# A change to a kernel

A Trainium2 kernel in Tile. Each change is traced through the code before it is run; then its result is given, and at the end why.

## The inputs

From the reference program:

~~~python
D_MODEL = 1024
BATCH = 1
SEQ = 1024
DEPTH = 1
GRID_W = 64
CTX_LEN = 256
D_HGRN = D_MODEL // 2
HGRN_DIM = 128
HGRN_HEADS = D_HGRN // HGRN_DIM
D_FOURIER = D_MODEL - D_HGRN
FOURIER_DIM = 128
FOURIER_GROUPS = D_FOURIER // FOURIER_DIM
D_MIX = D_HGRN + D_FOURIER
N_HGRN_PROJ = 5
D_IN = N_HGRN_PROJ * D_HGRN + D_FOURIER
D_FF = ((8 * D_MODEL // 3 + 127) // 128) * 128
CHUNK = 64
EPS = 1e-6
kernel_name = "hybrid_hgrn2_fnet_convffn_dit_block"
_first_inputs = setup_inputs
_narrow_inputs = setup_inputs
_drawn_inputs = setup_inputs
def setup_inputs(seed: int = 0) -> dict:
    key = jax.random.key(seed)
    ks = jax.random.split(key, 20)
    nrm = lambda k, shape, s: jax.random.normal(k, shape, jnp.float32) * s
    return {
        "x": nrm(ks[0], (BATCH, SEQ, D_MODEL), 1.0),
        "c": nrm(ks[1], (BATCH, D_MODEL), 1.0),
        "ctx": nrm(ks[2], (BATCH, CTX_LEN, D_MODEL), 1.0),
        "c_ctx": nrm(ks[3], (D_MODEL,), 1.0),
        "w_mod": nrm(ks[4], (DEPTH, D_MODEL, 6 * D_MODEL), 0.5 * D_MODEL ** -0.5),
        "b_mod": nrm(ks[5], (DEPTH, 6 * D_MODEL), 0.01),
        "norm1": 1.0 + nrm(ks[6], (DEPTH, D_MODEL), 0.01),
        "norm2": 1.0 + nrm(ks[7], (DEPTH, D_MODEL), 0.01),
        "w_in": nrm(ks[8], (DEPTH, D_MODEL, D_IN), D_MODEL ** -0.5),
        "lb_fwd": nrm(ks[9], (DEPTH + 1, D_HGRN), 0.5),
        "lb_bwd": nrm(ks[10], (DEPTH + 1, D_HGRN), 0.5),
        "hgrn_norm": 1.0 + nrm(ks[11], (DEPTH, HGRN_DIM), 0.01),
        "w_out": nrm(ks[12], (DEPTH, D_MIX, D_MODEL), D_MIX ** -0.5),
        "w_up": nrm(ks[13], (DEPTH, D_MODEL, 2 * D_FF), D_MODEL ** -0.5),
        "w_dw": nrm(ks[14], (DEPTH, 3, 3, D_FF), 1.0 / 3.0),
        "b_dw": nrm(ks[15], (DEPTH, D_FF), 0.01),
        "w_down": nrm(ks[16], (DEPTH, D_FF, D_MODEL), D_FF ** -0.5),
        "norm_f": 1.0 + nrm(ks[17], (D_MODEL,), 0.01),
    }
def setup_inputs(seed=0):
    import zlib
    import numpy as np
    out = dict(_first_inputs(seed))
    spreads = {}
    factors = {}
    for name, (base, spread) in spreads.items():
        noise = np.random.default_rng([zlib.crc32(name.encode()), seed]).standard_normal(out[name].shape)
        drawn = base * np.exp(spread * noise) if base else spread * noise
        out[name] = __import__('jax').numpy.asarray(drawn.astype(out[name].dtype))
    for name, factor in factors.items():
        out[name] = (out[name] * factor).astype(out[name].dtype)
    return out
def setup_inputs(seed=0):
    out = dict(_narrow_inputs(seed))
    wider = {'ctx': 12.0,
     'c_ctx': 12.0,
     'b_mod': 5.37,
     'norm1': 12.0,
     'norm2': 12.0,
     'lb_fwd': 12.0,
     'lb_bwd': 12.0,
     'hgrn_norm': 12.0,
     'b_dw': 12.0,
     'norm_f': 6.46}
    for name, times in wider.items():
        mean = out[name].mean()
        out[name] = (mean + times * (out[name] - mean)).astype(out[name].dtype)
    return out
def setup_inputs(seed=0):
    import zlib
    import numpy as np
    out = dict(_drawn_inputs(seed))
    spreads = {}
    factors = {'ctx': 8.0, 'lb_fwd': 3.374, 'lb_bwd': 3.408, 'hgrn_norm': 3.027}
    for name, (base, spread) in spreads.items():
        noise = np.random.default_rng([zlib.crc32(name.encode()), seed]).standard_normal(out[name].shape)
        drawn = base * np.exp(spread * noise) if base else spread * noise
        out[name] = __import__('jax').numpy.asarray(drawn.astype(out[name].dtype))
    for name, factor in factors.items():
        out[name] = (out[name] * factor).astype(out[name].dtype)
    return out
~~~

## The kernel

This version passes the check below. Parts that the changes do not touch are left out, as marked.

~~~python
# ... lines 1 to 4 stand in the diff
from concourse import mybir
F32 = mybir.dt.float32
F32R = mybir.dt.float32r
U8 = mybir.dt.uint8
AF = mybir.ActivationFunctionType
ALU = mybir.AluOpType
MUL, ADD, SUB = ALU.mult, ALU.add, ALU.subtract
P = 128
D = 1024
L = 1024
LC = 256
NK = 8
NT = 8
NH = 4
DFF = 2816
NF = DFF // P
CH = 64
NCH = L // CH
EPS = 1e-6
LN_FLOOR = 2.0 ** -63
V_BMOD, V_N1, V_N2, V_NF, V_HG, V_LB, V_BDW, V_WDW, V_C = 0, 48, 56, 64, 72, 73, 89, 111, 309
NV = 325
class Kern:
    def __init__(self, tc, pools, ins, out):
        self.tc, self.nc = tc, tc.nc
        self.sb, self.ps = pools
        self.I, self.out = ins, out
        self.n = 0
    def tile(self, shape, dt, tag):
        self.n += 1
        return self.sb[tag].tile(list(shape), dt, tag=tag, name=f"{tag}{self.n}")
    def pg(self, dt=F32, tag="pg", shape=(P, 1024)):
        return self.tile(shape, dt, tag)
    def sm(self, w, name):
        self.n += 1
# ... lines 40 to 56 stand in the diff
    def mm3(self, outs, steps):
        n = len(steps)
        for k, ((ah, al), bs) in enumerate(steps):
            for j, (a, w) in enumerate(((ah, 0), (ah, 1), (al, 0))):
                for o, b in zip(outs, bs):
                    self.mm(o, a, b[w], start=(k == 0 and j == 0), stop=(k == n - 1 and j == 2))
    def rsqrt_mean(self, ss, w, scale, name):
        nc = self.nc
        s, r, t = self.sm(w, name + "s"), self.sm(w, name + "r"), self.sm(w, name + "t")
        nc.vector.tensor_scalar(s, ss, scale, EPS, op0=MUL, op1=ADD)
# ... lines 67 to 70 left out
        nc.vector.scalar_tensor_tensor(r, t, 1.5, r, op0=ADD, op1=MUL)
        return r
    def token_rstd(self, ssacc, ntt, name, ptag="m"):
        pt = self.pst(ptag)
        for j in range(ntt):
            self.mm(pt[:, j * P:(j + 1) * P], ssacc[:, j * P:(j + 1) * P], self.ones)
        col = pt[:, :ntt * P].rearrange("p (j q) -> p j q", q=P)[:, :, 0]
        return self.rsqrt_mean(col, ntt, 1.0 / D, name)
    def row_bcast(self, r, ntt, pt, off=0):
        dg = self.pg(F32, "zt")
        dv = dg[:, :ntt * P].rearrange("p (j q) -> p j q", q=P)
        self.nc.vector.tensor_tensor(
            dv, self.ident.unsqueeze(1).to_broadcast([P, ntt, P]),
            r.unsqueeze(2).to_broadcast([P, ntt, P]), op=MUL)
        for j in range(ntt):
            self.mm(pt[:, off + j * P:off + (j + 1) * P], self.ones, dv[:, j, :])
    def modulated(self, src, a, sh, rbc, hi, lo):
        nc = self.nc
        w = src.shape[-1]
        tmp = self.pg(F32, "zt")[:, :w]
        nc.vector.scalar_tensor_tensor(tmp, src, a, rbc, op0=MUL, op1=MUL)
        nc.scalar.activation(hi, tmp, AF.Identity, bias=sh)
        nc.vector.scalar_tensor_tensor(lo, tmp, sh, hi.bitcast(F32), op0=ADD, op1=SUB)
    def consts(self):
        nc, I = self.nc, self.I
        c = self.sb["cst"]
        self.vec = c.tile([P, NV], F32, tag="vec", name="vec")
# ... lines 98 to 111 stand in the diff
        nc.vector.memset(self.mscan.rearrange("p (c j) -> p c j", j=CH)[:, :, 32:33], 0)
        v = self.vec
        self.silu_c = c.tile([P, 16], F32, tag="silu", name="silu_c")
        nc.scalar.activation(self.silu_c, v[:, V_C:V_C + 16], AF.Silu)
        self.b1 = c.tile([P, 16], F32, tag="b1", name="b1")
# ... lines 117 to 123 stand in the diff
        self.oml = c.tile([P, 2, 4], F32, tag="oml", name="oml")
        mx = c.tile([P, 2, 4], F32, tag="lbmx", name="lbmx")
        e0 = c.tile([P, 2, 4], F32, tag="lbe0", name="lbe0")
        e1 = c.tile([P, 2, 4], F32, tag="lbe1", name="lbe1")
        nc.vector.tensor_tensor(mx, lbv[:, :, 0], lbv[:, :, 1], op=ALU.max)
        nc.vector.tensor_tensor(e0, lbv[:, :, 0], mx, op=SUB)
        nc.vector.tensor_tensor(e1, lbv[:, :, 1], mx, op=SUB)
        nc.scalar.activation(e0, e0, AF.Exp)
        nc.scalar.activation(e1, e1, AF.Exp)
        nc.vector.tensor_tensor(mx, e0, e1, op=ADD)
        nc.vector.reciprocal(mx, mx)
        nc.vector.tensor_tensor(self.lb, e0, mx, op=MUL)
        nc.vector.tensor_tensor(self.oml, e1, mx, op=MUL)
        nc.vector.tensor_scalar(self.lb, self.lb, LN_FLOOR, None, op0=ALU.max)
        z = lambda n: c.tile([P, 512], F32, tag=n, name=n)
        self.sTB = [z("sTB0")]
# ... lines 140 to 181 stand in the diff
            if part == 2:
                t = self.sm(4, "mp")
                nc.vector.tensor_tensor(t, col, self.b1[:, 8 + o:12 + o], op=ADD)
                nc.vector.tensor_tensor(self.a2[:, o:o + 4], t, v[:, V_N2 + o:V_N2 + o + 4], op=MUL)
            else:
                dst = (self.gt1, self.sh2, None, self.gt2)[part]
                nc.vector.tensor_tensor(dst[:, o:o + 4], col, b, op=ADD)
# ... lines 189 to 194 stand in the diff
            self.load(x, I["xT"][kt])
            if kt == 0:
                self.consts()
            xs.append(x)
            sq = self.pg(F32, "zt")
            nc.scalar.activation(sq, x, AF.Square)
            if kt == 0:
# ... lines 202 to 207 stand in the diff
            nc.vector.tensor_copy(r[:, 4 * half:4 * half + 4], rr)
        pt = self.pst("g")
        self.row_bcast(r, 8, pt)
        rbc = self.pg()
        nc.scalar.copy(rbc, pt)
        self.hT = []
        self.v = None
        self.wzi = []
        zps = [self.pst("g"), self.pst("g")]
        zouts = [zps[i // 2][:, (i % 2) * 512:(i % 2 + 1) * 512] for i in range(4)]
# ... lines 218 to 234 stand in the diff
        for n, o in enumerate(zouts):
            self.zi_evac(o, n)
        for n in range(nfirst, NT):
            o = self.pst("m")
            for kt in range(NK):
                self.zi_step(o, self.hT[kt], n, kt)
            self.zi_evac(o, n)
    def zi_step(self, o, h, n, kt):
        wh, wl = self.wzi[kt // 2]
        q = slice((kt % 2) * 512, (kt % 2 + 1) * 512)
        t = slice(n * P, (n + 1) * P)
        self.mm(o, h[0][:, t], wh[:, q], start=(kt == 0), stop=False)
        self.mm(o, h[0][:, t], wl[:, q], start=False, stop=False)
        self.mm(o, h[1][:, t], wh[:, q], start=False, stop=(kt == NK - 1))
    def zi_evac(self, o, n):
        for h in range(NH):
            self.nc.scalar.copy(self.v[h][:, n * P:(n + 1) * P], o[:, h * P:(h + 1) * P])
    def start_ctx(self):
        nc, I = self.nc, self.I
        cs, sqs = [], []
        for i in range(2):
            x = self.pg()
            self.load(x, I["ctxT"][i])
            sq = self.pg(F32, "zt")
            nc.scalar.activation(sq, x, AF.Square)
            cs.append(x)
            sqs.append(sq)
        nc.vector.tensor_tensor(sqs[0], sqs[0], sqs[1], op=ADD)
        nc.vector.tensor_tensor(sqs[0][:, :512], sqs[0][:, :512], sqs[0][:, 512:], op=ADD)
        nc.vector.tensor_tensor(sqs[0][:, :256], sqs[0][:, :256], sqs[0][:, 256:512], op=ADD)
        r = self.token_rstd(sqs[0][:, :256], 2, "cx")
        pt = self.pst("m")
        self.row_bcast(r, 2, pt)
        rbc = self.tile([P, 256], F32, "acc")
        nc.scalar.copy(rbc, pt[:, :256])
# ... lines 270 to 279 stand in the diff
            o = self.pst("m")
# ... lines 281 to 288 stand in the diff
            w = slice(kt * P, (kt + 1) * P)
            steps.append(((hi[:, w], lo[:, w]),
# ... lines 291 to 297 stand in the diff
            q = slice(kt * P, (kt + 1) * P)
            steps.append(((w[0][:, q], w[1][:, q]), [self.hc[kt]]))
        self.mm3([out], steps)
    def head_gemm(self, h):
# ... lines 302 to 317 stand in the diff
        return g
    def hgrn(self, h, g):
        nc = self.nc
# ... lines 321 to 401 stand in the diff
            fc, wc = flip(cx[:, 0:256], d), flip(cx[:, 512:768], d)
            V.memset(wc[:, 255:256], 1.0)
            V.tensor_tensor_scan(wc[:, 0:255][:, ::-1], fc[:, 1:256][:, ::-1],
                                 self.ones[:, 0:1].to_broadcast([P, 255]), 1.0, op0=MUL, op1=MUL)
            V.scalar_tensor_tensor(cx[:, 256:512], cx[:, 256:512], oml[d], cx[:, 512:768], op0=MUL, op1=MUL)
# ... lines 407 to 436 stand in the diff
            po = self.pst("m")
# ... lines 438 to 445 stand in the diff
                sq = self.tile([P, P], F32, "sq")
                nc.scalar.activation(sq, o[:, blk(n)], AF.Square,
                                     accum_out=self.ssq[:, h * NT + n:h * NT + n + 1])
    def proj_nat(self, src, evac):
        for piece in range(2):
            ws = [self.wload(src[piece, i]) for i in range(2)]
            for half in range(2):
                pt = self.pst("g")
                for i in range(4):
                    n = 4 * half + i
                    t = slice(n * P, (n + 1) * P)
                    steps = []
                    for kt in range(NK):
                        q = slice((kt % 4) * 256, (kt % 4 + 1) * 256)
                        wh, wl = ws[kt // 4]
                        steps.append(((self.hT[kt][0][:, t], self.hT[kt][1][:, t]), [(wh[:, q], wl[:, q])]))
# ... lines 462 to 468 stand in the diff
                self.nc.scalar.copy(u[:, :, piece * 256:(piece + 1) * 256],
                                    pt[:, j * 512:(j + 1) * 512].rearrange("p (n c) -> p n c", n=2))
        self.proj_nat(self.I["wzu"], evac)
    def fnet(self):
        nc, V = self.nc, self.nc.vector
        U = self.U
        C = math.sqrt(0.5)
        s01, s23, d01, d23 = (self.pg() for _ in range(4))
        for o, a, b, op in ((s01, U[0], U[2], ADD), (s23, U[1], U[3], ADD), (d01, U[0], U[2], SUB), (d23, U[1], U[3], SUB)):
            V.tensor_tensor(o, a, b, op=op)
        lo, hi = slice(0, 512), slice(512, 1024)
        e02, o13, p02, p13 = (self.pg() for _ in range(4))
        V.tensor_tensor(e02, s01, s23, op=ADD)
        V.tensor_tensor(o13[:, lo], s01[:, lo], s23[:, lo], op=SUB)
        V.tensor_tensor(o13[:, hi], s23[:, hi], s01[:, hi], op=SUB)
# ... lines 484 to 493 left out
        G = [(g04[:, lo], None), (g1[:, lo], g1[:, hi]), (o13[:, lo], o13[:, hi]), (g3[:, lo], g3[:, hi]), (g04[:, hi], None)]
# ... lines 495 to 498 left out
        cc, sc, nsc = chan[:, 512:640], chan[:, 640:768], chan[:, 768:896]
        for g in range(4):
            gc = slice(g * P, (g + 1) * P)
            X = self.pg()
            X4 = self.tile([P, 256], F32, "acc")
            for pr in range(3):
                pt = self.pst("m")
                rs = (0, 1) if pr == 0 else ((2, 3) if pr == 1 else (4,))
                for i, r in enumerate(rs):
                    t = tw[r // 2][:, (r % 2) * 384:(r % 2 + 1) * 384] if r < 4 else tw[2][:, 0:384]
                    re, im = G[r]
                    o = pt[:, i * 256:(i + 1) * 256]
                    self.mm(o, re[:, gc], t[:, 128:384], start=True, stop=im is None)
                    if im is not None:
                        self.mm(o, im[:, gc], t[:, 0:256], start=False, stop=True)
                if pr < 2:
                    nc.scalar.copy(X.rearrange("p (c r m) -> p r c m", c=2, r=4)[:, 2 * pr:2 * pr + 2],
                                   pt.rearrange("p (r c m) -> p r c m", r=2, c=2))
# ... lines 517 to 523 stand in the diff
                    self.mm(pt, cc, re, start=True, stop=False)
                    self.mm(pt, sc, im, start=False, stop=True)
                else:
                    self.mm(pt[:, 0:128], cc, X4[:, 0:128], start=True, stop=False)
                    self.mm(pt[:, 0:128], sc, X4[:, 128:256], start=False, stop=True)
                    self.mm(pt[:, 128:512], cc, re[:, 128:512][:, ::-1], start=True, stop=False)
                    self.mm(pt[:, 128:512], nsc, im[:, 128:512][:, ::-1], start=False, stop=True)
                pv = pt.rearrange("p (r m) -> p r m", r=4)
                yv = lambda y: y.rearrange("p (m r) -> p r m", r=8)[:, 4 * half:4 * half + 4]
                nc.scalar.copy(yv(yh), pv)
                V.tensor_tensor(yv(yl), pv, yv(yh).bitcast(F32), op=SUB)
            self.y[NH + g] = (yh, yl)
# ... lines 536 to 541 left out
    def gate(self):
        nc, V = self.nc, self.nc.vector
        r = self.rsqrt_mean(self.ssq, 32, 1.0 / P, "ro")
        gn = self.vec[:, V_HG:V_HG + 1]
        for h in range(NH):
# ... lines 547 to 551 left out
            yh, yl = self.pg(F32R), self.pg(F32R)
# ... lines 553 to 561 left out
    def out_proj(self):
        nc, V, I = self.nc, self.nc.vector, self.I
        self.x1 = [self.pg() for _ in range(NK)]
        order = [4, 5, 6, 7, 0, 1, 2, 3]
        h2 = None
        for half in range(2):
            s = slice(half * 512, (half + 1) * 512)
            ssacc = None
            for d in range(NK):
                if half == 0:
                    self.load(self.x1[d], I["xT"][d])
                wh, wl = self.wload(I["wo"][d])
# ... lines 574 to 580 left out
                sq = self.pg(F32, "zt")
                nc.scalar.activation(sq[:, :512], self.x1[d][:, s], AF.Square)
                if d == 0:
                    ssacc = sq
                else:
                    V.tensor_tensor(ssacc[:, :512], ssacc[:, :512], sq[:, :512], op=ADD)
            r = self.token_rstd(ssacc[:, :512], 4, "n2", "c")
            pt = self.pst("c")
            self.row_bcast(r, 4, pt)
            if h2 is None:
                h2 = self.h2 = [{} for _ in range(NK)]
            for d in range(NK):
                if d % 2 == 0:
                    hh, hl = self.pg(F32R), self.pg(F32R)
                q = slice((d % 2) * 512, (d % 2 + 1) * 512)
                h2[d][half] = (hh[:, q], hl[:, q])
                self.modulated(self.x1[d][:, s], self.a2[:, d:d + 1], self.sh2[:, d:d + 1], pt, *h2[d][half])
# ... lines 598 to 605 stand in the diff
            nc.scalar.activation(cv, pa, AF.Identity, bias=v[:, V_BDW + ff:V_BDW + ff + 1], scale=w9(4))
            a3, c3 = a.rearrange("p (r c) -> p r c", c=64), cv.rearrange("p (r c) -> p r c", c=64)
            for dr in (-1, 0, 1):
                for dc in (-1, 0, 1):
                    if dr == 0 and dc == 0:
                        continue
                    ro, co = slice(max(0, -dr), 16 - max(0, dr)), slice(max(0, -dc), 64 - max(0, dc))
                    ri, ci = slice(max(0, dr), 16 + min(0, dr)), slice(max(0, dc), 64 + min(0, dc))
# ... lines 614 to 624 stand in the diff
                units = [(d, half) for half in range(2) for d in range(NK)]
                ssacc = None
                for d, half in units:
                    s = slice(half * 512, (half + 1) * 512)
                    pt = self.pst("m")
# ... lines 630 to 633 left out
                    V.scalar_tensor_tensor(x[:, s], pt, self.gt2[:, d:d + 1], x[:, s], op0=MUL, op1=ADD)
                    if last:
                        ssacc = self.final(d, half, ssacc)
                pend = []
    def final(self, d, half, ssacc):
        nc, V = self.nc, self.nc.vector
        s = slice(half * 512, (half + 1) * 512)
        x = self.x1[d]
        sq = self.pg(F32, "zt")
        nc.scalar.activation(sq[:, :512], x[:, s], AF.Square)
        nc.scalar.activation(x[:, s], x[:, s], AF.Copy, scale=self.vec[:, V_NF + d:V_NF + d + 1])
        if d == 0:
            ssacc = sq
        else:
# ... lines 648 to 654 stand in the diff
            pt = self.pst("g")
            for j in range(NK):
                nc.tensor.transpose(pt[:, j * P:(j + 1) * P], self.x1[j][:, t], self.ident)
            ob = self.pg(F32, "wr")
            nc.scalar.activation(ob, pt, AF.Copy, scale=r[:, i:i + 1])
            self.load(self.out[n], ob)
        return ssacc
    def run(self):
        self.o, self.y = {}, {}
        self.start()
        self.start_ctx()
        self.n += 1
        self.ssq = self.sb["cst"].tile([P, 32], F32, tag="ssq", name="ssq")
# ... lines 668 to 694 stand in the diff
        ang = 2 * np.pi * ((p * (8 * m + r)) % L) / L
        blk = np.concatenate([np.sin(ang), np.cos(ang), -np.sin(ang)], axis=1)
        i, o = (r // 2, (r % 2) * 384) if r < 4 else (2, 0)
        dft[i, :, o:o + 384] = blk
    ang = 2 * np.pi * ((p * m) % P) / P
    sc = 1.0 / math.sqrt(L * P)
    dft[2, :, 512:896] = np.concatenate([np.cos(ang), np.sin(ang), -np.sin(ang)], axis=1) * sc
    c["dft"] = dft.astype(np.float32)
    return c
def lay_out(x, c, ctx, c_ctx, w_mod, b_mod, norm1, norm2, w_in, lb_fwd, lb_bwd,
            hgrn_norm, w_out, w_up, w_dw, b_dw, w_down, norm_f):
    A = np.ascontiguousarray
    w_mod, w_in, w_out, w_up, w_down = w_mod[0], w_in[0], w_out[0], w_up[0], w_down[0]
    col = lambda v: np.asarray(v).reshape(-1, P).T
    vec = np.concatenate([
# ... lines 710 to 717 left out
    nat = lambda a: win[:, :, a:a + 512].reshape(2, 4, P, 2, 256).transpose(3, 0, 2, 1, 4).reshape(2, 2, P, 1024)
# ... lines 719 to 724 left out
        "wT": np.stack([ctile(4 + i) for i in range(8)] + [ctile(i) for i in range(4)]),
# ... lines 726 to 749 left out
~~~

## The check

Each version is built for the chip and then run in the instruction-level simulator with its race detector on. The run must end, and the outputs must be finite and agree with the reference within bounds. A version can fail by a data race, a semaphore race, a deadlock, NaN or inf, wrong values, a read of memory that it has not written, or a refusal by the build. The simulator fills memory that was never written with NaN and refuses most reads of bytes that still belong to an earlier tile. Tile gives a tile its slot at its first write; tiles of one tag take their slots in the order in which the code first writes them, while other ready work may be reordered; a deadlock over slots is found when the kernel is built. The race detector takes semaphore waits and drains, with what follows from them, as order. Queue order serves between TensorE's matmuls and transposes, except in the row-tile case below; on another engine it does not order a compute instruction's write after an earlier compute instruction's read, whatever the distance. It also counts as data races, when nothing orders them, two engines on one PSUM bank and 32-partition quadrant, reads included; two matmuls from different row tiles of one tiling mode into one bank and quadrant; and two Pool instructions in which different Q7 cores both read or both write the same 16 partitions, the cores being counted from each operand's start partition. A wait on an engine's compute instruction covers its earlier compute instructions. Most reads of SBUF or PSUM bytes last written under another tensor's name are refused, padding included.

## Change 1, to the kernel above

~~~diff
--- before.py
+++ after.py
@@ -1,4 +1,5 @@
 import math
+from contextlib import ExitStack
 import numpy as np
 import concourse.bass as bass
 import concourse.tile as tile
@@ -40,17 +41,18 @@
         return self.sb["sm"].tile([P, w], F32, tag=name, name=f"{name}_{self.n}")
     def pst(self, tag):
         self.n += 1
-        return self.ps[tag].tile([P, 1024 if tag == "g" else 512], F32, tag=tag, name=f"ps{tag}{self.n}")
+        return self.ps["ps" + tag].tile([P, 1024 if tag == "g" else 512], F32, tag=tag, name=f"ps{tag}{self.n}")
     def load(self, dst, src):
         self.nc.sync.dma_start(dst, src)
     def split(self, raw, hi, lo):
         self.nc.scalar.copy(hi, raw)
         self.nc.vector.tensor_tensor(lo, raw, hi.bitcast(F32), op=SUB)
-    def wload(self, src):
-        raw = self.pg(F32, "wr")
-        self.load(raw, src)
-        hi, lo = self.pg(F32R, "wh"), self.pg(F32R, "wl")
-        self.split(raw, hi, lo)
+    def wload(self, src, th="wh", tl="wl"):
+        with self.tc.high_priority():
+            raw = self.pg(F32, "wr")
+            self.load(raw, src)
+            hi, lo = self.pg(F32R, th), self.pg(F32R, tl)
+            self.split(raw, hi, lo)
         return hi, lo
     def mm(self, out, lhsT, rhs, start=True, stop=True):
         self.nc.tensor.matmul(out, lhsT, rhs, start=start, stop=stop)
@@ -98,14 +100,15 @@
         self.load(self.vec, I["vec"])
         self.ident = c.tile([P, P], F32, tag="ident", name="ident")
         self.load(self.ident, I["square"][:, 0:P])
-        mk = self.tile([P, 3 * P], F32, "zt")
-        self.load(mk, I["square"][:, P:4 * P])
+        mk = self.tile([P, 4 * P], F32, "zt")
+        self.load(mk, I["square"][:, P:5 * P])
         self.ones = c.tile([P, P], F32, tag="ones", name="ones")
         nc.vector.memset(self.ones, 1.0)
-        self.maskF = c.tile([P, P], U8, tag="maskF", name="maskF")
+        self.maskX = c.tile([P, P], U8, tag="maskX", name="maskX")
+        self.maskL = c.tile([P, P], U8, tag="maskL", name="maskL")
+        self.maskA = c.tile([P, P], U8, tag="maskA", name="maskA")
         self.maskB = c.tile([P, P], U8, tag="maskB", name="maskB")
-        self.maskX = c.tile([P, P], U8, tag="maskX", name="maskX")
-        for i, m in enumerate((self.maskF, self.maskB, self.maskX)):
+        for i, m in enumerate((self.maskX, self.maskL, self.maskA, self.maskB)):
             nc.vector.tensor_copy(m, mk[:, i * P:(i + 1) * P])
         self.mscan = c.tile([P, L], U8, tag="mscan", name="mscan")
         nc.vector.memset(self.mscan, 1)
@@ -117,7 +120,7 @@
         nc.vector.tensor_scalar(self.b1[:, 0:8], v[:, V_BMOD + 8:V_BMOD + 16], 1.0, None, op0=ADD)
         nc.vector.tensor_scalar(self.b1[:, 8:16], v[:, V_BMOD + 32:V_BMOD + 40], 1.0, None, op0=ADD)
         mk = lambda n: c.tile([P, 8], F32, tag=n, name=n)
-        self.sh1, self.a1, self.sh1c, self.a1c = mk("sh1"), mk("a1"), mk("sh1c"), mk("a1c")
+        self.sh, self.a = (c.tile([P, 2, 8], F32, tag=n, name=n) for n in ("sh1", "a1"))
         self.gt1, self.sh2, self.a2, self.gt2 = mk("gt1"), mk("sh2"), mk("a2"), mk("gt2")
         lbv = v[:, V_LB:V_LB + 16].rearrange("p (d r h) -> p d r h", d=2, r=2)
         self.lb = c.tile([P, 2, 4], F32, tag="lb", name="lb")
@@ -140,42 +143,44 @@
         self.sTF = [z("sTF0")]
         for t in self.sTB + self.sTF:
             nc.vector.memset(t, 0.0)
-    def mod_pair(self, ft, which):
+    def mod_pair(self, ft):
         nc, v = self.nc, self.vec
-        acc = self.tile([P, 256], F32, "acc")
+        sc = self.silu_c.rearrange("p (w k) -> p k w", w=2)
+        pr = self.pst("c")
         for half in range(2):
-            w = self.pg(F32, "wr")
-            self.load(w, self.I["wm1"][ft, half])
-            wv = w.rearrange("p (k q) -> p k q", q=256)
+            w = self.wm1.pop(0)
             for k in range(4):
-                kt = 4 * half + k
-                s = self.silu_c[:, which * 8 + kt:which * 8 + kt + 1]
-                if kt == 0:
-                    nc.vector.tensor_scalar(acc, wv[:, k, :], s, None, op0=MUL)
-                else:
-                    nc.vector.scalar_tensor_tensor(acc, wv[:, k, :], s, acc, op0=MUL, op1=ADD)
-        pt = self.pst("c")
-        self.mm(pt[:, 0:P], acc[:, 0:P], self.ones)
-        self.mm(pt[:, P:2 * P], acc[:, P:2 * P], self.ones)
-        sh, a = (self.sh1, self.a1) if which == 0 else (self.sh1c, self.a1c)
-        nc.vector.tensor_scalar(sh[:, ft:ft + 1], pt[:, 0:1], v[:, V_BMOD + ft:V_BMOD + ft + 1], None, op0=ADD)
-        nc.vector.scalar_tensor_tensor(a[:, ft:ft + 1], pt[:, P:P + 1], self.b1[:, ft:ft + 1],
-                                       v[:, V_N1 + ft:V_N1 + ft + 1], op0=ADD, op1=MUL)
+                self.mm(pr[0:2, 0:256], sc[:, 4 * half + k, :], w[:, k * 256:(k + 1) * 256],
+                        start=(half == 0 and k == 0), stop=(half == 1 and k == 3))
+        row = self.tile([P, 256], F32, "acc")
+        nc.vector.tensor_copy(row[0:2, :], pr[0:2, 0:256])
+        pt = self.pst("m")
+        self.mm(pt[:, 0:P], row[0:2, 0:P], self.ident[0:2, :])
+        self.mm(pt[:, P:2 * P], row[0:2, P:2 * P], self.ident[0:2, :])
+        nc.vector.tensor_scalar(self.sh[:, :, ft], pt[:, 0:2], v[:, V_BMOD + ft:V_BMOD + ft + 1], None, op0=ADD)
+        nc.vector.tensor_scalar(self.a[:, :, ft], pt[:, P:P + 2], self.b1[:, ft:ft + 1],
+                                v[:, V_N1 + ft:V_N1 + ft + 1], op0=ADD, op1=MUL)
+    def mod_load(self, ft):
+        if ft < NK:
+            for half in range(2):
+                w = self.pg()
+                self.load(w, self.I["wm1"][ft, half])
+                self.wm1.append(w)
     def mod_part(self, part):
         nc, v = self.nc, self.vec
-        acc = self.pg(F32, "ma")
-        for kt in range(NK):
-            w = self.pg(F32, "wm")
-            self.load(w, self.I["wm2"][part, kt])
-            s = self.silu_c[:, kt:kt + 1]
-            if kt == 0:
-                nc.vector.tensor_scalar(acc, w, s, None, op0=MUL)
-            else:
-                nc.vector.scalar_tensor_tensor(acc, w, s, acc, op0=MUL, op1=ADD)
         for half in range(2):
+            acc = self.tile([P, 512], F32, "ma")
+            for kt in range(NK):
+                w = self.tile([P, 512], F32, "wm")
+                self.load(w, self.I["wm2"][part, kt, :, half * 512:(half + 1) * 512])
+                s = self.silu_c[:, kt:kt + 1]
+                if kt == 0:
+                    nc.vector.tensor_scalar(acc, w, s, None, op0=MUL)
+                else:
+                    nc.vector.scalar_tensor_tensor(acc, w, s, acc, op0=MUL, op1=ADD)
             pt = self.pst("c")
             for j in range(4):
-                self.mm(pt[:, j * P:(j + 1) * P], acc[:, (4 * half + j) * P:(4 * half + j + 1) * P], self.ones)
+                self.mm(pt[:, j * P:(j + 1) * P], acc[:, j * P:(j + 1) * P], self.ones)
             col = pt.rearrange("p (j q) -> p j q", q=P)[:, :, 0]
             o = 4 * half
             b = v[:, V_BMOD + 8 * (part + 2) + o:V_BMOD + 8 * (part + 2) + o + 4]
@@ -189,6 +194,7 @@
     def start(self):
         nc, I = self.nc, self.I
         xs = []
+        self.wm1 = []
         ssacc = None
         for kt in range(NK):
             x = self.pg()
@@ -202,6 +208,8 @@
                 ssacc = sq
             else:
                 nc.vector.tensor_tensor(ssacc, ssacc, sq, op=ADD)
+        self.mod_load(0)
+        self.mod_load(1)
         r = self.sm(8, "rx")
         for half in range(2):
             rr = self.token_rstd(ssacc[:, half * 512:(half + 1) * 512], 4, f"x{half}")
@@ -218,17 +226,24 @@
         zm = self.pst("m")
         zouts.append(zm[:, :])
         nfirst = len(zouts)
+        def load_zi(i):
+            raw = self.pg(F32, "wr")
+            self.load(raw, I["wzi"][i])
+            hi, lo = self.pg(F32R), self.pg(F32R)
+            self.split(raw, hi, lo)
+            self.wzi.append((hi, lo))
+        load_zi(0)
+        self.mod_load(2)
+        self.mod_pair(0)
         for kt in range(NK):
-            self.mod_pair(kt, 0)
-            if kt % 2 == 0:
-                raw = self.pg(F32, "wr")
-                self.load(raw, I["wzi"][kt // 2])
-                hi, lo = self.pg(F32R), self.pg(F32R)
-                self.split(raw, hi, lo)
-                self.wzi.append((hi, lo))
+            self.mod_load(kt + 3)
+            if kt % 2 == 1 and kt < NK - 1:
+                load_zi((kt + 1) // 2)
             hh, hl = self.pg(F32R), self.pg(F32R)
-            self.modulated(xs[kt], self.a1[:, kt:kt + 1], self.sh1[:, kt:kt + 1], rbc, hh, hl)
+            self.modulated(xs[kt], self.a[:, 0, kt:kt + 1], self.sh[:, 0, kt:kt + 1], rbc, hh, hl)
             self.hT.append((hh, hl))
+            if kt + 1 < NK:
+                self.mod_pair(kt + 1)
             for n, o in enumerate(zouts):
                 self.zi_step(o, self.hT[kt], n, kt)
         self.v = [self.pg() for _ in range(NH)]
@@ -270,10 +285,9 @@
         hh, hl = [self.pg(F32R) for _ in range(2)], [self.pg(F32R) for _ in range(2)]
         self.hc = []
         for kt in range(NK):
-            self.mod_pair(kt, 1)
             q = slice((kt % 4) * 256, (kt % 4 + 1) * 256)
             hi, lo = hh[kt // 4][:, q], hl[kt // 4][:, q]
-            self.modulated(cs[kt // 4][:, q], self.a1c[:, kt:kt + 1], self.sh1c[:, kt:kt + 1], rbc, hi, lo)
+            self.modulated(cs[kt // 4][:, q], self.a[:, 1, kt:kt + 1], self.sh[:, 1, kt:kt + 1], rbc, hi, lo)
             self.hc.append((hi, lo))
         self.vc = self.pg()
         for n in range(2):
@@ -281,8 +295,8 @@
             for kt in range(NK):
                 self.zi_step(o, self.hc[kt], n, kt)
             nc.scalar.copy(self.vc[:, n * 512:(n + 1) * 512], o)
-    def proj_T(self, src, h, width=L):
-        hi, lo = self.wload(src)
+    def proj_T(self, w, h):
+        hi, lo = w
         pt = self.pst("g")
         steps = []
         for kt in range(NK):
@@ -291,7 +305,7 @@
                           [h[kt][0], h[kt][1]] if isinstance(h[kt], dict) else
                           [(h[kt][0][:, s], h[kt][1][:, s]) for s in (slice(0, 512), slice(512, 1024))]))
         self.mm3([pt[:, 0:512], pt[:, 512:1024]], steps)
-        return pt, (hi, lo)
+        return pt
     def proj_ctx(self, out, w):
         steps = []
         for kt in range(NK):
@@ -302,16 +316,17 @@
         nc = self.nc
         g = {}
         g["q"] = self.pg(F32, "zt")
-        pt, _ = self.proj_T(self.I["wT"][8 + h], self.hT)
+        pt = self.proj_T(self.wload(self.I["wT"][8 + h]), self.hT)
         nc.scalar.activation(g["q"], pt, AF.Silu)
         for d in range(2):
-            pt, w = self.proj_T(self.I["wT"][4 * d + h], self.hT)
+            w = self.wload(self.I["wT"][4 * d + h])
+            pt = self.proj_T(w, self.hT)
             sg, sgm = self.pg(F32, "zt"), self.pg(F32, "zt")
             nc.scalar.activation(sg, pt, AF.Sigmoid)
             nc.scalar.activation(sgm, pt, AF.Sigmoid, scale=-1.0)
             pc = self.pst("c")
             self.proj_ctx(pc[:, :256], w)
-            cx = self.pg(F32, "cx")
+            cx = self.tile([P, 768], F32, f"cx{d}")
             nc.scalar.activation(cx[:, 0:256], pc[:, :256], AF.Sigmoid)
             nc.scalar.activation(cx[:, 256:512], pc[:, :256], AF.Sigmoid, scale=-1.0)
             g[d] = (sg, sgm, cx)
@@ -321,81 +336,34 @@
         V = nc.vector
         flip = lambda ap, d: ap if d == 0 else ap[:, ::-1]
         chunks = lambda ap, d: flip(ap, d).rearrange("p (c j) -> p c j", j=CH)
-        bc = lambda ap, w=CH: ap.unsqueeze(2).to_broadcast([P, ap.shape[1], w])
+        blk = lambda n: slice(n * P, (n + 1) * P)
         q = g["q"]
+        v = self.v[h]
         lbs = [self.lb[:, d, h:h + 1] for d in range(2)]
         oml = [self.oml[:, d, h:h + 1] for d in range(2)]
         st = [{}, {}]
         for d in range(2):
-            sg, sgm, cx = g[d]
-            V.tensor_scalar(sg, sg, oml[d], lbs[d], op0=MUL, op1=ADD)
+            V.tensor_scalar(g[d][0], g[d][0], oml[d], lbs[d], op0=MUL, op1=ADD)
         for d in range(2):
             lf = st[d]["lf"] = self.pg()
             nc.scalar.activation(lf, g[d][0], AF.Ln)
         for d in range(2):
-            dd = st[d]["d"] = self.pg()
-            L3, D3 = chunks(st[d]["lf"], d), chunks(dd, d)
-            V.tensor_tensor_scan(flip(dd, d), flip(st[d]["lf"], d), self.mscan, 0.0, op0=ADD, op1=MUL)
-            T = self.sm(16, f"T{d}")
-            V.tensor_tensor(T, D3[:, :, 31], L3[:, :, 32], op=ADD)
-            V.tensor_tensor(D3[:, :, 0:32], D3[:, :, 0:32], bc(T, 32), op=SUB)
+            lf = st[d]["lf"]
+            L3 = chunks(lf, d)
+            T = self.sm(16, "T")
+            V.tensor_copy(T, L3[:, :, 32])
+            V.tensor_tensor_scan(flip(lf, d), flip(lf, d), self.mscan, 0.0, op0=ADD, op1=MUL)
+            V.tensor_tensor(T, T, L3[:, :, 31], op=ADD)
+            V.tensor_tensor(L3[:, :, 0:32], L3[:, :, 0:32], T.unsqueeze(2).to_broadcast([P, NCH, 32]), op=SUB)
+        K4, Q4 = self.pg(F32, "k8", (P, 2112)), self.pg(F32, "k8", (P, 2112))
+        cut = lambda t: t.rearrange("p (u a j) -> p a u j", u=2, j=32)
+        views = lambda t: [cut(t[:, 0:2112])[:, 0:32:2], cut(t[:, 32:2016])[:, 0:31:2][:, :, ::-1]]
+        kv, qv = views(K4), views(Q4)
+        kS, kB, qB, qS = K4[:, 0:1024], K4[:, 1024:2048], Q4[:, 0:1024], Q4[:, 1024:2048]
+        nat = lambda t: t.rearrange("p (c u j) -> p c u j", u=2, j=32)
         for d in range(2):
-            nc.scalar.activation(st[d]["lf"], st[d]["d"], AF.Exp, scale=-1.0)
-            nc.scalar.activation(st[d]["d"], st[d]["d"], AF.Exp)
-        kx, qx = self.pg(), self.pg()
-        for d in range(2):
-            s = st[d]
-            f, sgm, _ = g[d]
-            E2, E1 = s["lf"], s["d"]
-            f3, E13, E23 = chunks(f, d), chunks(E1, d), chunks(E2, d)
-            A, Z = self.sm(16, f"A{d}"), self.sm(16, f"Z{d}")
-            ZA, AZ = self.sm(8, f"ZA{d}"), self.sm(8, f"AZ{d}")
-            G = s["G"] = self.sm(8, f"G{d}")
-            V.tensor_tensor(A, f3[:, :, 0], E23[:, :, 0], op=MUL)
-            V.tensor_copy(Z, E13[:, :, 63])
-            A2, Z2 = A.rearrange("p (n b) -> p n b", b=2), Z.rearrange("p (n b) -> p n b", b=2)
-            V.tensor_tensor(ZA, Z2[:, :, 0], A2[:, :, 0], op=MUL)
-            V.tensor_tensor(AZ, A2[:, :, 1], Z2[:, :, 1], op=MUL)
-            V.tensor_tensor(G, ZA, AZ, op=MUL)
-            V.scalar_tensor_tensor(E2, sgm, oml[d], E2, op0=MUL, op1=MUL)
-            V.tensor_tensor(E1, q, E1, op=MUL)
-            pair = lambda t: flip(t, d).rearrange("p (n b j) -> p n b j", b=2, j=CH)
-            k4, q4, kx4, qx4 = pair(E2), pair(E1), pair(kx), pair(qx)
-            V.tensor_tensor(kx4[:, :, 0], k4[:, :, 0], bc(Z2[:, :, 0]), op=MUL)
-            V.tensor_tensor(qx4[:, :, 1], q4[:, :, 1], bc(A2[:, :, 1]), op=MUL)
-            s["f"] = (k4, q4, kx4, qx4, A2, Z2, ZA, AZ)
-            s["kt"], s["qt"] = E2, E1
-            kz = s["kz"] = self.pg()
-            kz3 = chunks(kz, d)
-            V.memset(kz3[:, :, 32:64], 0.0)
-            V.tensor_copy(kz3[:, :, 0:32], chunks(E2, d)[:, :, 0:32])
-        v = self.v[h]
-        sT = self.pg()
-        blk = lambda n: slice(n * P, (n + 1) * P)
-        for half in range(2):
-            pf, px, pb = self.pst("m"), self.pst("m"), self.pst("m")
-            for i in range(4):
-                t = blk(4 * half + i)
-                self.mm(px[:, blk(i)], kx[:, t], qx[:, t])
-                hv = lambda ap, w: ap.rearrange("p (b u j) -> p b u j", u=2, j=32)[:, :, w]
-                for d, o in ((0, pf[:, blk(i)]), (1, pb[:, blk(i)])):
-                    qt = st[d]["qt"][:, t]
-                    self.mm(hv(o, d), st[d]["kz"][:, t], hv(qt, d))
-                    self.mm(hv(o, 1 - d), st[d]["kt"][:, t], hv(qt, 1 - d))
-            sTF, sTB = self.sTF[half % len(self.sTF)], self.sTB[half % len(self.sTB)]
-            four = lambda t: t.rearrange("p (n q) -> p n q", q=P)
-            mb = lambda m: m.unsqueeze(1).to_broadcast([P, 4, P])
-            V.copy_predicated(four(sTF), mb(self.maskF), four(pf))
-            V.copy_predicated(four(sTF), mb(self.maskX), four(px))
-            V.copy_predicated(four(sTB), mb(self.maskB), four(pb))
-            V.tensor_tensor(sT[:, half * 512:(half + 1) * 512], sTF, sTB, op=ADD)
-        for d in range(2):
-            k4, q4, kx4, qx4, A2, Z2, ZA, AZ = st[d]["f"]
-            V.tensor_tensor(k4[:, :, 0], kx4[:, :, 0], bc(AZ), op=MUL)
-            V.tensor_tensor(k4[:, :, 1], k4[:, :, 1], bc(Z2[:, :, 1]), op=MUL)
-            V.tensor_tensor(q4[:, :, 0], q4[:, :, 0], bc(A2[:, :, 0]), op=MUL)
-            V.tensor_tensor(q4[:, :, 1], qx4[:, :, 1], bc(ZA), op=MUL)
-            st[d]["k2"], st[d]["q2"] = st[d]["kt"], st[d]["qt"]
+            nc.scalar.activation(kv[d], nat(st[d]["lf"]), AF.Exp, scale=-1.0)
+            nc.scalar.activation(qv[d], nat(st[d]["lf"]), AF.Exp)
         for d in range(2):
             cx = g[d][2]
             V.tensor_scalar(cx[:, 0:256], cx[:, 0:256], oml[d], lbs[d], op0=MUL, op1=ADD)
@@ -407,30 +375,81 @@
             pt = self.pst("m")
             for j in range(2):
                 nc.tensor.transpose(pt[:, j * P:(j + 1) * P], cx[:, 256 + j * P:256 + (j + 1) * P], self.ident)
-            nc.scalar.copy(cx[:, 768:1024], pt[:, 0:256])
+            nc.scalar.copy(cx[:, 0:256], pt[:, 0:256])
             for j in range(2):
-                self.mm(pt[:, 256:384], cx[:, 768 + j * P:768 + (j + 1) * P],
+                self.mm(pt[:, 256:384], cx[:, j * P:(j + 1) * P],
                         self.vc[:, j * 512 + h * P:j * 512 + (h + 1) * P], start=(j == 0), stop=(j == 1))
-            S = st[d]["S"] = self.pg()
-            nc.scalar.copy(S[:, 0:P], pt[:, 256:384])
+            s0 = st[d]["s0"] = self.tile([P, P], F32, f"s0{d}")
+            nc.scalar.copy(s0, pt[:, 256:384])
+        kx, qx = self.pg(), self.pg()
+        pair = lambda t: t.rearrange("p (n b u j) -> p n b u j", b=2, u=2, j=32)
+        chunk = lambda view, b: view.rearrange("p (n b) u j -> p n b u j", b=2)[:, :, b]
+        bc = lambda ap: ap.unsqueeze(2).unsqueeze(3).to_broadcast([P, NT, 2, 32])
         for d in range(2):
             s = st[d]
-            nat = lambda n: blk(n if d == 0 else NT - 1 - n)
-            kn = self.pg()
-            k2, S = s["k2"], s["S"]
+            f = g[d][0]
+            c0, c1 = (0, 1) if d == 0 else (1, 0)
+            A, Z = self.sm(16, f"A{d}"), self.sm(16, f"Z{d}")
+            ZA, AZ = self.sm(8, f"ZA{d}"), self.sm(8, f"AZ{d}")
+            G = s["G"] = self.sm(8, f"G{d}")
+            f3 = f.rearrange("p (c j) -> p c j", j=CH)
+            V.tensor_tensor(A, f3[:, :, 0 if d == 0 else 63],
+                            kv[d][:, :, d, 31 * d], op=MUL)
+            V.tensor_copy(Z, qv[d][:, :, 1 - d, 31 * (1 - d)])
+            A2, Z2 = A.rearrange("p (n b) -> p n b", b=2), Z.rearrange("p (n b) -> p n b", b=2)
+            V.tensor_tensor(ZA, Z2[:, :, c0], A2[:, :, c0], op=MUL)
+            V.tensor_tensor(AZ, A2[:, :, c1], Z2[:, :, c1], op=MUL)
+            V.tensor_tensor(G, ZA, AZ, op=MUL)
+            for u in range(2):
+                V.scalar_tensor_tensor(kv[d][:, :, u], nat(g[d][1])[:, :, u], oml[d], kv[d][:, :, u], op0=MUL, op1=MUL)
+            V.tensor_tensor(qv[d], nat(q), qv[d], op=MUL)
+            s["f"] = (c0, c1, A2, Z2, ZA, AZ)
+            V.tensor_tensor(pair(kx)[:, :, c0], chunk(kv[d], c0), bc(Z2[:, :, c0]), op=MUL)
+            V.tensor_tensor(pair(qx)[:, :, c1], chunk(qv[d], c1), bc(A2[:, :, c1]), op=MUL)
+        sT = self.pg()
+        for half in range(2):
+            sTF, sTB = self.sTF[half % len(self.sTF)], self.sTB[half % len(self.sTB)]
+            four = lambda t: t.rearrange("p (n q) -> p n q", q=P)
+            ns = [4 * half + i for i in range(4)]
+            for mask, dst, ops in (
+                    (self.maskX, sTF, [(kx[:, blk(n)], qx[:, blk(n)]) for n in ns]),
+                    (self.maskL, sTF, [(kS[:, blk(n)], qS[:, blk(n)]) for n in ns]),
+                    (self.maskA, sTF, [(kS[:, blk(n)], qB[:, blk(n)]) for n in ns]),
+                    (self.maskB, sTB, [(kB[:, blk(n)], qS[:, blk(n)]) for n in ns])):
+                pt = self.pst("m")
+                for i, (a, b) in enumerate(ops):
+                    self.mm(pt[:, blk(i)], a, b)
+                V.copy_predicated(four(dst), mask.unsqueeze(1).to_broadcast([P, 4, P]), four(pt))
+            V.tensor_tensor(sT[:, half * 512:(half + 1) * 512], sTF, sTB, op=ADD)
+        for d in (1, 0):
+            c0, c1, A2, Z2, ZA, AZ = st[d]["f"]
+            k2 = st[d]["k2"] = self.pg() if d else kx
+            V.tensor_tensor(pair(k2)[:, :, c0], pair(kx)[:, :, c0], bc(AZ), op=MUL)
+            V.tensor_tensor(pair(k2)[:, :, c1], chunk(kv[d], c1), bc(Z2[:, :, c1]), op=MUL)
+        for d in (1, 0):
+            c0, c1, A2, Z2, ZA, AZ = st[d]["f"]
+            q2 = st[d]["q2"] = self.pg() if d else qx
+            V.tensor_tensor(pair(q2)[:, :, c1], pair(qx)[:, :, c1], bc(ZA), op=MUL)
+            V.tensor_tensor(pair(q2)[:, :, c0], chunk(qv[d], c0), bc(A2[:, :, c0]), op=MUL)
+        S8, N8 = self.pg(F32, "k8", (P, 2112)), self.pg(F32, "k8", (P, 2112))
+        for d in range(2):
+            s = st[d]
+            tok = lambda n: n if d == 0 else NT - 1 - n
+            kn, S = N8[:, d * 1024:(d + 1) * 1024], S8[:, d * 1024:(d + 1) * 1024]
+            s["S"] = [s["s0"]] + [S[:, blk(n)] for n in range(7)]
             for half in range(2):
                 cnt = 4 if half == 0 else 3
                 pt = self.pst("m")
                 for i in range(cnt):
-                    nc.tensor.transpose(pt[:, blk(i)], k2[:, nat(4 * half + i)], self.ident)
+                    nc.tensor.transpose(pt[:, blk(i)], s["k2"][:, blk(tok(4 * half + i))], self.ident)
                 nc.scalar.copy(kn[:, half * 512:half * 512 + cnt * P], pt[:, :cnt * P])
                 pu = self.pst("m")
                 for i in range(cnt):
                     n = 4 * half + i
-                    self.mm(pu[:, blk(i)], kn[:, blk(n)], v[:, nat(n)])
+                    self.mm(pu[:, blk(i)], kn[:, blk(n)], v[:, blk(tok(n))])
                 for i in range(cnt):
                     n = 4 * half + i
-                    V.scalar_tensor_tensor(S[:, blk(n + 1)], S[:, blk(n)], s["G"][:, n:n + 1], pu[:, blk(i)],
+                    V.scalar_tensor_tensor(s["S"][n + 1], s["S"][n], s["G"][:, tok(n):tok(n) + 1], pu[:, blk(i)],
                                            op0=MUL, op1=ADD)
         o = self.o[h] = self.pg()
         for half in range(2):
@@ -438,8 +457,8 @@
             for i in range(4):
                 n = 4 * half + i
                 self.mm(po[:, blk(i)], sT[:, blk(n)], v[:, blk(n)], start=True, stop=False)
-                self.mm(po[:, blk(i)], st[0]["q2"][:, blk(n)], st[0]["S"][:, blk(n)], start=False, stop=False)
-                self.mm(po[:, blk(i)], st[1]["q2"][:, blk(n)], st[1]["S"][:, blk(NT - 1 - n)], start=False, stop=True)
+                self.mm(po[:, blk(i)], st[0]["q2"][:, blk(n)], st[0]["S"][n], start=False, stop=False)
+                self.mm(po[:, blk(i)], st[1]["q2"][:, blk(n)], st[1]["S"][NT - 1 - n], start=False, stop=True)
             nc.scalar.copy(o[:, half * 512:(half + 1) * 512], po)
             for i in range(4):
                 n = 4 * half + i
@@ -462,7 +481,7 @@
                     self.mm3([pt[:, i * 256:(i + 1) * 256]], steps)
                 evac(piece, half, pt)
     def fnet_proj(self):
-        self.U = [self.pg() for _ in range(4)]
+        self.U = [self.pg(F32, "zt") for _ in range(4)]
         def evac(piece, half, pt):
             for j in range(2):
                 u = self.U[2 * half + j].rearrange("p (n c) -> p n c", n=2)
@@ -517,7 +536,11 @@
                 else:
                     nc.scalar.copy(X4, pt[:, 0:256])
             re, im = X[:, 0:512], X[:, 512:1024]
-            yh, yl = self.pg(F32R), self.pg(F32R)
+            if g < 2:
+                y8 = self.pg(F32R, "k8", (P, 2048))
+                yh, yl = y8[:, :1024], y8[:, 1024:]
+            else:
+                yh, yl = self.pg(F32R), self.pg(F32R)
             for half in range(2):
                 pt = self.pst("m")
                 if half == 0:
@@ -598,8 +621,12 @@
     def ffn(self, GROUP=2):
         nc, V, I, v = self.nc, self.nc.vector, self.I, self.vec
         pend = []
+        nxt = [self.wload(I["wup"][0, j]) for j in range(2)]
         for ff in range(NF):
-            pa, _ = self.proj_T(I["wup"][ff, 0], self.h2)
+            cur = nxt
+            pa = self.proj_T(cur[0], self.h2)
+            if ff + 1 < NF:
+                nxt = [self.wload(I["wup"][ff + 1, j]) for j in range(2)]
             a, cv = self.pg(F32, "zt"), self.pg(F32, "zt")
             w9 = lambda t: v[:, V_WDW + ff * 9 + t:V_WDW + ff * 9 + t + 1]
             nc.scalar.copy(a, pa)
@@ -614,11 +641,12 @@
                     V.scalar_tensor_tensor(c3[:, ro, co], a3[:, ri, ci], w9((dr + 1) * 3 + dc + 1), c3[:, ro, co],
                                            op0=MUL, op1=ADD)
             nc.scalar.activation(cv, cv, AF.Gelu_apprx_tanh)
-            pu, _ = self.proj_T(I["wup"][ff, 1], self.h2)
+            pu = self.proj_T(cur[1], self.h2)
             V.tensor_tensor(cv, cv, pu, op=MUL)
-            gh, gl = self.pg(F32R), self.pg(F32R)
+            gt = "gx" if ff % 2 else "pg"
+            gh, gl = self.pg(F32R, gt), self.pg(F32R, gt)
             self.split(cv, gh, gl)
-            wd = self.wload(I["wd"][ff])
+            wd = self.wload(I["wd"][ff], "wd", "wd")
             pend.append((wd, (gh, gl)))
             if len(pend) == GROUP or ff == NF - 1:
                 last = ff == NF - 1
@@ -648,7 +676,7 @@
             V.tensor_tensor(ssacc[:, :512], ssacc[:, :512], sq[:, :512], op=ADD)
         if d < NK - 1:
             return ssacc
-        r = self.token_rstd(ssacc[:, :512], 4, "nf", "c")
+        r = self.token_rstd(ssacc[:, :512], 4, "nf")
         for i in range(4):
             n = 4 * half + i
             t = slice(n * P, (n + 1) * P)
@@ -668,27 +696,42 @@
         for h in range(NH):
             g = self.head_gemm(h)
             self.hgrn(h, g)
-            self.mod_part(h)
         self.fnet_proj()
+        self.mod_part(0)
         self.fnet()
         self.gate_proj()
+        self.mod_part(2)
         self.gate()
+        self.mod_part(1)
         self.out_proj()
+        self.mod_part(3)
+        self.phase("ffn")
         self.ffn()
-BUFS = dict(pg=34, zt=5, cx=1, wr=2, wh=2, wl=2, wm=1, ma=1, acc=2, sq=2, sm=2, cst=1)
-PSB = dict(g=2, m=3, c=1)
-def body(tc, ins, out, stop=None):
-    from contextlib import ExitStack
-    with ExitStack() as st:
-        sb = {k: st.enter_context(tc.tile_pool(name=k, bufs=b)) for k, b in BUFS.items()}
-        ps = {k: st.enter_context(tc.tile_pool(name="ps" + k, bufs=b, space=bass.MemoryType.PSUM)) for k, b in PSB.items()}
-        k = Kern(tc, (sb, ps), ins, out)
+BUFS = dict(cst=1, sm=2, pg=30, wr=2, wh=2, wl=2)
+PHASES = {
+    "mix": (dict(zt=5, cx0=1, cx1=1, s00=1, s01=1, wm=2, ma=1, acc=2, sq=1, k8=2), dict(m=3, c=1)),
+    "ffn": (dict(zt=4, wd=4, gx=4), dict(m=4)),
+}
+def body(tc, ins, out):
+    with ExitStack() as st, ExitStack() as inner:
+        opened = lambda s, bufs, **kw: {
+            k: s.enter_context(tc.tile_pool(name=k, bufs=b, **kw)) for k, b in bufs.items()}
+        sb = opened(st, BUFS)
+        k = Kern(tc, (sb, opened(st, {"psg": 2}, space=bass.MemoryType.PSUM)), ins, out)
+        def phase(name):
+            inner.close()
+            a, b = PHASES[name]
+            k.sb.update(opened(inner, a))
+            k.ps.update(opened(inner, {"ps" + t: n for t, n in b.items()}, space=bass.MemoryType.PSUM))
+        k.phase = phase
+        phase("mix")
         k.run()
-    return k
 def shape_constants():
     s, t = np.arange(P)[:, None], np.arange(P)[None, :]
-    same = (s // CH) == (t // CH)
-    c = {"square": np.concatenate([s == t, same & (s <= t), same & (s >= t), ~same], axis=1).astype(np.float32)}
+    same, near, first = s // 64 == t // 64, s // 32 == t // 32, t % 64 < 32
+    le, ge = near & (s <= t), near & (s >= t)
+    c = {"square": np.concatenate([s == t, ~same, same & ~near, np.where(first, le, ge), np.where(first, ge, le)],
+                                  axis=1).astype(np.float32)}
     dft = np.zeros((3, P, 1024), np.float64)
     p, m = np.arange(P)[:, None], np.arange(P)[None, :]
     for r in range(5):
~~~

### Trace

1. Hunks in order.
 - Import of `ExitStack`; `pst` looks up `self.ps["ps" + tag]`; `wload` gains tags `th`, `tl` and `high_priority`.
 - `consts`: `square` is read as 4 mask blocks; `maskX/L/A/B` are U8 [128,128]; `self.sh` and `self.a` are [P,2,8].
 - `mod_pair`: TensorE form with PSUM tags "c" and "m", `row` in "acc". `mod_load` puts `wm1` halves in tag "pg". `mod_part` works in halves of 512 columns.
 - `start`: `load_zi` and `mod_load` run ahead. `start_ctx`: uses `self.a[:, 1]`.
 - `proj_T` takes weights; `cx0`/`cx1` are 768 wide.
 - `hgrn`: `K4`, `Q4`, `S8`, `N8` in tag "k8"; `kz`, `d`, `kn` and `S` leave "pg"; `s0` tiles are added.
 - `fnet_proj`: `U` in "zt"; `y8` in "k8".
 - `ffn`: tags "wd" and "gx", weights one step ahead. `final`: PSUM tag "m".
 - `run`: `mod_part` is moved, a phase switch is added. `BUFS`: pg goes from 34 to 30. `shape_constants` changes.

2. PSUM banks. Mix phase: `psg` 2 tiles of 4 KiB = 4 banks, m=3, c=1, total 8. Ffn phase: 4 + m=4 = 8. `proj_T` uses "g", the down projection "m", and `final` "m" and "g". No "c" is asked for after `phase("ffn")`, because `out_proj` and `mod_part(3)` run before it. Closed.

3. SBUF in bytes per partition, mix phase.
 - pg 30·4096 = 122880; wr, wh, wl 24576; zt 20480; cx0 and cx1 6144; s0 1024; wm 4096; ma 2048; acc 2048; sq 512; k8 2·8448 = 16896. Sum 200704.
 - cst, each tag rounded up to 32: 1312+512+512+512+1024+64+64+128+128+160+4096+128 = 8640.
 - sm from the printed tags: about 1440·2 = 2880.
 - Total 212224 against about 208 KiB. It fits narrowly.
 - Ffn phase: 147456 + 16384·3 = 196608 before cst and sm, which is smaller. Closed.

4. `mod_pair` operands. `sc[:, 4*half+k, :]` is [128,2], w is [128,256], and the output is `pr[0:2, 0:256]`. The group opens at half 0, k 0 and closes at half 1, k 3. Then `row[0:2, 0:P]` as lhsT [2,128] with `self.ident[0:2, :]` as rhs puts the two rows in columns 0 and 1 of a [128,128] result. Reads of `pt[:, 0:2]` and `pt[:, P:P + 2]` fall on written columns. `row` is written only on partitions 0:2 and read only there. `(pt + b1)*n1` matches the former formula. Legal and right.

5. The `k8` views: is every byte of `kS` and `kB` written?
 - Direction 0: `cut(t[:, 0:2112])` has a=33 and u stride 1056, so u=0 lands at 64c and u=1 at 1056+64c.
 - Direction 1: base 32, a=31, u stride 992, u reversed, so u=0 lands at 32+992+64c = 1024+64c and u=1 at 32+64c.
 - Columns 0:1024 and 1024:2048 are both fully covered by c = 0..15. The unread tail is 2048:2112. Closed.

6. "pg" slots inside `start`, 30 available.
 - First trip (kt=0): xs 8, rbc 1, wzi 2, wm1 6 (factors 1, 2, 3), hT 2 = 19.
 - Middle trip (kt=4): xs 4, rbc 1, wzi 6, wm1 6, hT 10 = 27.
 - kt=5, with `load_zi(3)`: xs 3, rbc 1, wzi 8, wm1 4, hT 12 = 28.
 - kt=7: xs 1, rbc 1, wzi 8, hT 16 = 26.
 - Then `self.v = [self.pg() for _ in range(NH)]`: hT 16 + wzi 8 + v 4 = 28. It fits.

7. "pg" slots inside `start_ctx`. `x = self.pg()` twice gives cs 2, for 30 in use. The next pg tiles are `hh, hl = [self.pg(F32R) for _ in range(2)], ...`, four more. Does any earlier tile free a slot first?
 - hT: `head_gemm` later reads `self.hT` through `proj_T`, so all 16 stay.
 - v: `v = self.v[h]` is read in `hgrn`, so all 4 stay.
 - wzi: `self.zi_step(o, self.hc[kt], n, kt)` reads `self.wzi[kt // 2]` after `hc` exists, so all 8 stay.
 - cs[0]: it is read by `modulated` for kt 0..3, and that same call writes `hh[0]` first, so it cannot go before `hh[0]` has a slot.
 So the first write of `hh[0]` asks for slot 31 of 30.

8. Could reordering avoid this? The context GEMM reads hc (4) and wzi (8). hT (16) was written before, since one tag is first written in code order, and is read later. v (4) also precedes in that order. That would be 32 tiles live at one moment even with both cs gone, above 30, if no wzi is released before all of hc is written. The earlier pool of 34 is met exactly by 28+2+4 = 34, which agrees with the count.

9. The heads, as a check on the counting. Base is hT 16, hc 4, vc 1, and v plus o together 4, as `v[h]` dies when head h ends: 25. The former code adds lf/d 4, kx/qx 2, kz 2, sT 1 = 34, its constant. The new code adds kx, qx, sT, `k2` and `q2` of direction 1 = 30; when `o` is written both `k2` tiles are dead. So 30 is enough in the heads but not in `start_ctx`, whose buffers the diff leaves in "pg".

10. Remaining places. `U` takes 4 of 5 "zt", free by then of head tiles. In `ffn`, "wd" takes two tiles per ff and GROUP=2 makes 4, matching wd=4. For "gx", odd ff uses 2 of 4. `wload` under `high_priority` does not change the order within a tag. Nothing here fails earlier.

11. Weighing. Operand shapes, PSUM banks and SBUF space close. The slot shortage in `start_ctx` is certain on every schedule: the first context `modulated` waits for a "pg" slot that only later readers, themselves behind it, can release. The forecast is a slot deadlock found when the kernel is built.

Verdict before the run: it deadlocks (chance of passing: 4 in 100).

### Result

The version deadlocked.

~~~text
DeadlockException: Deadlock detected!
Tile ma473_3169 (needed by I-3172, InstTensorScalarPtr from kernel.py::178) is waiting for a slot of tag 'ma' of pool 'ma' (bufs=1); all of that tag's slots are held by ma463_3138.
Tile wm476_3176 (needed by I-3177, InstDMACopy from kernel.py::46) is waiting for a slot of tag 'wm' of pool 'wm' (bufs=2); all of that tag's slots are held by wm474_3170, wm475_3173.
Tile zt136_764 (needed by I-765, InstTensorScalarPtr from kernel.py::93) is waiting for a slot of tag 'zt' of pool 'zt' (bufs=5); all of that tag's slots are held by zt131_744, zt132_748, zt133_752, zt134_756, zt135_760.
Tile pg129_742 (needed by I-747, InstTensorScalarPtr from kernel.py::95) is waiting for a slot of tag 'pg' of pool 'pg' (bufs=30); all of that tag's slots are held by pg100_541, pg101_542, pg106_578, pg107_579, pg109_599, pg110_600, pg111_601, pg112_602, pg118_714, pg127_740, pg38_257, pg39_258, pg47_285, pg48_286, pg56_328, pg57_329, pg58_332, pg59_333, pg66_373, pg67_374, pg75_416, pg76_417, pg77_420, pg78_421, pg85_461, pg86_462, pg92_500, pg93_501, pg94_504, pg95_505.
Tile wh220_1304 (needed by I-1306, InstTensorCopy from kernel.py::48) is waiting for a slot of tag 'wh' of pool 'wh' (bufs=2); all of that tag's slots are held by wh149_889, wh157_976.
Tile wr231_1445 (needed by I-1446, InstDMACopy from kernel.py::46) is waiting for a slot of tag 'wr' of pool 'wr' (bufs=2); all of that tag's slots are held by wr219_1302, wr223_1358.
Tile psg159_980 (needed by I-981, InstMatmult from kernel.py::58) is waiting for a slot of tag 'g' of pool 'psg' (bufs=2); all of that tag's slots are held by psg147_837, psg151_893.
Tile psc162_1033 (needed by I-1034, InstMatmult from kernel.py::58) is waiting for a slot of tag 'c' of pool 'psc' (bufs=1); all of that tag's slots are held by psc154_946.
If the tiles on a line above must be live at the same time, raise bufs= for their tag or give some of them another tag.
[cut]
~~~

## Trying a fix

pg129 is `hl[0]`, refused at bufs=30 while pg109 to pg112 (`v`), 24 `hT`/`wzi` tiles, pg118 (`cs[1]`) and pg127 (`hh[0]`) hold pg. Four slots are missing; k8 idles until `hgrn`, so half of `wzi` fits there.

~~~diff
--- before.py
+++ after.py
@@ -230,5 +230,9 @@
             raw = self.pg(F32, "wr")
             self.load(raw, I["wzi"][i])
-            hi, lo = self.pg(F32R), self.pg(F32R)
+            if i < 2:
+                w8 = self.pg(F32R, "k8", (P, 2048))
+                hi, lo = w8[:, :1024], w8[:, 1024:]
+            else:
+                hi, lo = self.pg(F32R), self.pg(F32R)
             self.split(raw, hi, lo)
             self.wzi.append((hi, lo))
~~~

Before `hc`, pg holds 16 hT, 4 v, 4 wzi and 2 cs, 26; the four hc tiles make exactly 30, and `vc` follows once cs is dead. Both k8 slots free after the context GEMM, before `K4` and `Q4` need them. SBUF space is unchanged. The risk is a hidden fault: fnet's left-out tiles, or wrong values in the rewritten heads. The head masks and layouts agree on paper, so passing is more likely. Chance of passing: 80 in 100.

The patched version passed the check.

The patched version passed, so four `wzi` tiles in "k8" cure the shortage, and the masks and layouts of the heads hold in the check; it was not run on a chip. The change stays whole. What is given up is the idleness of "k8": the first `K4` and `Q4` must wait for the context GEMM's last reads of `wzi`. With both `cs` tiles still held, "pg" has no spare slot in `start_ctx`. The try's "Four slots are missing" overstates the shortage: at the refused write 28 tiles with `cs[1]`, `hh[0]` and `hl[0]`, 31 against 30 slots, lack one, and four are lacking only while all of `hc`, all of `wzi` and both `cs` tiles are held.

## Why change 1 failed

The deciding rule is that a tile keeps its slot until its last reader. It is inferred from the message's list of held tiles; the check's text says only when a slot is taken. Before the change 34 slots covered the 31 tiles that must be live together (28 with `cs[1]`, `hh[0]` and `hl[0]`), and even 28 + 2 + 4 with both `cs` tiles still held. The change moved tiles of the heads out of "pg", but in `start_ctx` it left `wzi`, `cs` and `hc` there.

On a chip. The build stops while the instructions are being ordered, so no program exists and nothing reaches a chip.

The trace in hindsight. The forecast was right: step 6's 28 with `cs[1]`, `hh[0]` and `hl[0]` are 31 live tiles against 30 slots, on any order. Step 7 is false where it says that `cs[0]` "cannot go before `hh[0]` has a slot". `modulated` reads its source only into the "zt" tile, and with zt=5 the reads for kt 0 to 3 can finish before any `hi` is written. `cs[0]` was released and `hh[0]` took a slot, so the refused write was `lo` into `hl[0]`, not the first write of `hh[0]`. The same slip makes step 11's "the first context `modulated` waits" true only of its last line. Step 8's 28 + 2 + 4 = 34 is for the same reason an upper count, not a peak that the code must reach: `cs` can be read out before all of `hc` is written, so the match with the old pool of 34 proves nothing. The held list confirms step 6's 28. The patched version bears out that the heads fit in 30 "pg" slots, as step 9 counted, and that SBUF space holds.

To carry over. When a change cuts a tag's `bufs` and moves only some phases' tiles out of it, recount the tiles that must be live together in every phase that still uses the tag, here `start_ctx` as well as the heads.
